# A change to a kernel

A Trainium2 kernel in raw Bass. Each change is traced through the code before it is run; then its result is given, and at the end why.

## The inputs

From the reference program:

~~~python
D_MODEL = 1024
BATCH = 1
SEQ = 1024
DEPTH = 2
DEC_BATCH = 8
DEC_SEQ = 1
PAST_LEN = 8192
PAGE_SIZE = 128
N_EVEN = (DEPTH + 1) // 2
N_ODD = DEPTH // 2
D_MIX = D_MODEL
D_HALF = D_MIX // 2
H_A = 4
DV_A = D_HALF // H_A
DK_A = DV_A // 2
GLA_RANK = 16
GLA_TAU = 16.0
H_B = 4
DV_B = D_HALF // H_B
DK_B = DV_B // 2
ROPE_BASE = 10000.0
H_C = 4
DK_C = D_HALF // H_C
DV_C = D_HALF // H_C
D_RG = D_HALF
RG_BLOCKS = 8
RG_BW = D_RG // RG_BLOCKS
RG_C = 8.0
CONV_W = 4
D_FF = (8 * D_MODEL + 3 * 256 - 1) // (3 * 256) * 256
CHUNK = 64
EPS = 1e-6
EVEN_SIZES = (H_A * DK_A, H_A * DK_A, H_A * DV_A, D_HALF, GLA_RANK,
              H_B * DK_B, H_B * DK_B, H_B * DV_B, D_HALF)
ODD_SIZES = (H_C * DK_C, H_C * DK_C, H_C * DV_C, H_C, H_C, H_C * DV_C, D_RG, D_RG)
D_IN_EVEN = sum(EVEN_SIZES)
D_IN_ODD = sum(ODD_SIZES)
kernel_name = "hybrid_gla_retnet_mlstm_rglru_step"
~~~

The reference program's inputs, by name, type and shape:

~~~text
x_prompt: float32 [1, 1024, 1024]
x_sample: float32 [8, 1, 1024]
state_gla: float32 [1, 8, 4, 64, 128]
state_ret: float32 [1, 8, 4, 64, 128]
state_mlstm_C: float32 [1, 8, 4, 128, 128]
state_mlstm_n: float32 [1, 8, 4, 128]
state_mlstm_m: float32 [1, 8, 4]
state_rglru_h: float32 [1, 8, 512]
state_rglru_conv: float32 [1, 8, 3, 512]
norm_mix: float32 [2, 1024]
norm_ffn: float32 [2, 1024]
norm_final: float32 [1024]
even_w_in: float32 [1, 1024, 3088]
even_w_lr: float32 [1, 16, 256]
even_b_lr: float32 [1, 256]
even_gn_gla: float32 [1, 512]
even_gn_ret: float32 [1, 512]
even_w_out: float32 [1, 1024, 1024]
odd_w_in: float32 [1, 1024, 3080]
ml_b_i: float32 [1, 4]
ml_b_f: float32 [1, 4]
odd_gn_ml: float32 [1, 512]
rg_conv_w: float32 [1, 4, 512]
rg_conv_b: float32 [1, 512]
rg_w_r: float32 [1, 8, 64, 64]
rg_b_r: float32 [1, 512]
rg_w_i: float32 [1, 8, 64, 64]
rg_b_i: float32 [1, 512]
rg_lam: float32 [1, 512]
odd_w_out: float32 [1, 1024, 1024]
ffn_w_up: float32 [2, 1024, 5632]
ffn_w_down: float32 [2, 2816, 1024]
~~~

## The kernel

This version passes the check below. Parts that the changes do not touch are left out, as marked.

~~~python
from contextlib import ExitStack
import numpy as np
import concourse.bass as bass
from concourse import mybir
F32 = mybir.dt.float32
F32R = mybir.dt.float32r
ALU = mybir.AluOpType
ACT = mybir.ActivationFunctionType
P = 128
D = 1024
KT = D // P
TP = 1024
NS = 8
NT = TP + NS
DFF = 2816
NF = DFF // P
NG = NF // 2
EPS = 1e-6
TAU = 16.0
HD = 128
DK = 64
# ... lines 22 to 25 left out
A, B = 0, 1
W = (512, 520)
C = 128
NC = 4
R0, R1, REF = 31, 95, 63
B_IN, B_OUT, B_FFN = 0, 24, 32
NB = B_FFN + 3 * NF
PC = {}
def _columns():
    at = 0
# ... lines 36 to 39 left out
        at += n
    return at
# ... lines 42 to 55 stand in the diff
                    add(("nrv", N_FFN[L, X]))
                add(("up", L, X, g, q))
                if q % 2:
                    add(("hh", L, X, g, q // 2))
                if q == 2:
                    add(("hl", L, X, g, 0))
                for s in at.get((g, q), ()):
# ... lines 63 to 71 stand in the diff
                        for s in at.get((g, 4), ()):
# ... lines 73 to 103 stand in the diff
            for ph in range(3):
                g, q = places[ph]
                at.setdefault((g + places[3][c], q), []).append((kind, X, c, ph))
        at.setdefault((places[0][0] + places[3][NC], places[0][1]), []).append((kind, X, NC, 0))
        return at
    def out(L, X, n, after):
        for m in range(KT):
            add(("out", L, X, m))
            if m:
                add(("xs", n, m - 1))
            for s in after.get(m, ()):
                add(s)
        add(("xs", n, KT - 1))
    def merge(*ds):
        at = {}
        for d in ds:
            for k, v in d.items():
                at.setdefault(k, []).extend(v)
        return at
    def mix(L, X):
        return [("mx", L, X, h) for h in range(8)]
# ... lines 125 to 166 left out
    at = {}
# ... lines 168 to 199 left out
        at = {}
# ... lines 201 to 207 left out
    def rows(X):
        return {(0, 0): [("r1", X, 0)], (0, 1): [("r1", X, 1)], (0, 2): [("r1", X, 2)], (1, 0): [("p1", X)]}
    projections(A, 4, recurrent(A))
    ffn(0, B, 5, merge(rows(A), scan("s1", A, ((0, 2), (0, 4), (1, 1), (1, 2, 4, 6, 8))),
                       {(9, 0): mix(1, A)[0:2], (9, 1): mix(1, A)[2:4], (9, 2): mix(1, A)[4:6], (9, 3): mix(1, A)[6:8]}))
    out(1, A, 6, {2: [("nrm", 5), ("nrv", 5)]})
# ... lines 214 to 227 stand in the diff
        it = order()
        self.u, self.bank, self.free, self.ev, self.evac = {}, {}, {}, {}, {}
        self.blocks, self.blk = [], {}
        used = [None] * 4
        count = {"D": 0, "A": 0}
        cur = 0
        n_units = 0
        src_first, src_end = [], []
        down = {}
        self.rs_end = {}
        rs_cur = {A: 0, B: 0}
        for x in it:
# ... lines 240 to 254 stand in the diff
            cur += nb
            self.u[x] = u
            self.bank[u] = b
            before = {"D": 0, "A": 0}
            for n in range(b, b + nb):
                if used[n] is not None:
                    e, c = self.ev[used[n]]
# ... lines 262 to 267 stand in the diff
            self.evac[x] = count[e]
            if k in ("sm", "in", "up"):
                rs_cur[X] = count[e]
            new = []
            if k == "sm":
                new = [("sm", x[1])]
            elif k == "in":
                new = [NB * x[1] + x[3]]
            elif k == "out":
                new = [NB * x[1] + B_OUT + x[3]]
# ... lines 278 to 292 stand in the diff
                    at = NB * x[1] + B_FFN + (8 + g * 6 if g < NG - 1 else 4 + (NG - 1) * 6)
                    new = [at, at + 1]
# ... lines 295 to 305 left out
        self.end = src_end
        self.n_units = n_units
        after = {}
# ... lines 309 to 318 left out
        assert sum(1 for x in out if x[0] == "w") == len(self.blocks)
    def done(self, x):
        return self.u[x] + 1
def build(nc, a, o):
    pl = Plan()
    ctx = ExitStack()
    with ctx:
        top = [nc.sbuf_base + (-nc.sbuf_base) % 64]
        def at(name, shape, dt, offset):
            return nc.alloc_sbuf_tensor_at(name, shape, dt, offset=offset, align_bytes=16)
# ... lines 329 to 335 left out
        U = KT * W[B] * 4
        RB = W[B] * 4
        rP, rQ, rSA, rSB = region(2 * U), region(2 * U), region(3 * U), region(3 * U)
        wreg = region(4 * 8192)
        wh = [at(f"wh{s}", [P, D], F32R, wreg + 8192 * s) for s in range(4)]
        wl = [at(f"wl{s}", [P, D], F32R, wreg + 8192 * s + 4096) for s in range(4)]
        wr = [at(f"wr{s}", [P, D], F32, wreg + 8192 * s + 4096) for s in range(4)]
        cc, par = sb("cc", NCC), sb("par", NPC)
        rs = [sb("rsA", W[A]), sb("rsB", W[B])]
# ... lines 345 to 350 left out
        xhA, xlA = at("xh0", [P, KT * W[A]], F32R, rP), at("xl0", [P, KT * W[A]], F32R, rP + U)
        xhB0, xlB0 = at("xh1", [P, KT * W[B]], F32R, rQ), at("xl1", [P, KT * W[B]], F32R, rQ + U)
# ... lines 353 to 358 stand in the diff
        hidh = at("hidh", [P, 4 * W[B]], F32R, rQ)
        hidl = at("hidl", [P, 4 * W[B]], F32R, rQ + 4 * RB)
        hf = at("hf", [P, 4 * W[B]], F32, rQ + 4 * RB)
# ... lines 362 to 364 left out
        for (L, X), b in sbase.items():
# ... lines 366 to 384 left out
        Pm, vtok, ktok, on = tw("Pm", 1024, 12800), tw("vtok", 1024, 16896), tw("ktok", 512, 20992), tw("on", 1024, 23040)
        GS = tw("GS", 512, 27136)
# ... lines 387 to 392 left out
        vb = at("vb", [P, 8], F32, mreg + 688)
# ... lines 394 to 429 left out
        ps = ctx.enter_context(nc.psum_tensor("ps", [P, 8, 512], F32))
        def sem(name):
            return ctx.enter_context(nc.semaphore(name))
        s_w = [sem(f"w{s}") for s in range(4)]
        x_in = [sem(f"x_in{m}") for m in range(KT)]
        s_rsw = [sem(f"rsw{n}") for n in range(2)]
        s_prep = [sem(f"prep{X}") for X in (A, B)]
        s_ret = [sem(f"ret{X}") for X in (A, B)]
        s_rgc = [sem(f"rgc{X}") for X in (A, B)]
        (s_const, s_par, s_warm, s_smp, s_smp1, s_odd, s_st0, s_ss0, s_st1, s_ss1, s_rgo, s_y) = (sem(n) for n in (
# ... lines 440 to 445 stand in the diff
            "si", "sr", "hh", "hl", "ga", "mh", "ml", "fin"))
        (s_lf, s_ln, s_lg, s_fx, s_cos, s_rot, s_glr) = (sem(n) for n in ("lf", "ln", "lg", "fx", "cos", "rot", "glr"))
        (s_sc, s_tr, s_kt, s_o, s_kv, s_p, s_m, s_on, s_st, s_var, s_e, s_tok, s_std, s_qk, s_F) = (sem(n) for n in (
            "sc", "tr", "kt", "o", "kv", "p", "m", "on", "st", "var", "e", "tok", "std", "qk", "F"))
        (s_qt, s_pk, s_km, s_kvs, s_sf, s_sn, s_qo, s_q1, s_qm, s_q2, s_qm2, s_q3, s_q4, s_qx) = (sem(n) for n in (
            "qt", "pk", "km", "kvs", "sf", "sn", "qo", "q1", "qm", "q2", "qm2", "q3", "q4", "qx"))
        (s_ra, s_rb, s_rp, s_rc, s_re, s_pt, s_pa, s_pw) = (sem(n) for n in (
            "ra", "rb", "rp", "rc", "re", "pt", "pa", "pw"))
        (s_bc, s_ty, s_kt1, s_in, s_o1, s_ar, s_my, s_pp, s_y1, s_v1, s_d, s_tk1, s_it, s_s1) = (sem(n) for n in (
            "bc", "ty", "kt1", "in", "o1", "ar", "my", "pp", "y1", "v1", "d", "tk1", "it", "s1"))
        (s_xc, s_lam, s_lam2, s_th, s_rat, s_rsq, s_ru) = (sem(n) for n in ("xc", "lam", "lam2", "th", "rat", "rsq", "ru"))
# ... lines 457 to 465 stand in the diff
            return t[:, j * W[X]:(j + 1) * W[X]]
        def cut(ap, X):
            return ap if X == A else ap.rearrange("p (c w) -> p c w", c=2)
        def bank(b, X, first=0, end=P):
# ... lines 470 to 472 left out
        def heads(t, X, first, n, lo, hi, e=slice(0, P)):
# ... lines 474 to 481 left out
        def source_ready(eng, n, m):
            X = NORMS[n][0]
# ... lines 484 to 492 stand in the diff
            return 16 if L == 0 else 36
        def side_by_side(s):
# ... lines 495 to 503 left out
        def _(sp):
# ... lines 505 to 522 left out
            def transfer(name, m=None):
# ... lines 524 to 584 left out
                elif name == "smp1out":
                    sp.wait_ge(s_sn1, NS)
                    sp.dma_start(o["ss_odd"].rearrange("b p n -> p b n"),
# ... lines 588 to 593 stand in the diff
                    sp.wait_ge(s_unit, pl.done(("out", 0, A, KT - 1)))
                sp.wait_ge(s_evd, pl.evac["in", 0, X, j])
# ... lines 596 to 599 left out
            def final(m):
                sp.wait_ge(s_fin, m + 2)
                src = x[A][:].rearrange("p (m t) -> p m t", m=KT)
                sp.dma_start(o["yT"][:, m:m + 2, 0:W[A]], src[:, m:m + 2, :]).then_inc(s_y, 16)
            def final_half(c):
                src = x[B][:].rearrange("p (m t) -> p m t", m=KT)
                for m in range(0, KT, 2):
                    sp.wait_ge(s_fin, KT * (1 + c) + m + 2)
                    sp.dma_start(o["yT"][:, m:m + 2, 512 + 260 * c:772 + 260 * c],
                                 src[:, m:m + 2, 260 * c:260 * c + 260]).then_inc(s_y, 16)
            for k, *v in pl.items:
                if k == "w":
                    weights(v[0])
                elif k == "dma":
# ... lines 614 to 619 stand in the diff
                    final_half(v[0])
            sp.wait_ge(s_st0, 16)
            sp.wait_ge(s_ss0, 16)
            sp.wait_ge(s_st1, 32)
            sp.wait_ge(s_ss1, 48)
# ... lines 625 to 627 left out
        def _(pe):
            started = set()
            def banks_free(u):
                ge(pe, s_evd, pl.free[u]["D"])
                ge(pe, s_eva, pl.free[u]["A"])
            def weights_ready(u):
                for n in pl.blk[u]:
                    pe.wait_ge(s_hi, n + 1)
                    if n < 3:
                        pe.wait_ge(s_lod, n + 1)
                    else:
                        pe.wait_ge(s_lo, n - 2)
# ... lines 640 to 648 stand in the diff
                s, b = pl.blk[u][0] % 4, pl.bank[u]
                sh, sl = src
# ... lines 651 to 685 left out
            def on_x(u, X, n, cols):
                fresh = None
                if n not in started:
                    started.add(n)
                    fresh = lambda k: x_tile_ready(n, k)
                dense(u, X, cols, split_of(n), fresh)
            def on_mix(u, L, X):
# ... lines 693 to 728 stand in the diff
                pe.wait_ge(s_acce, 6)
                pe.matmul(ps[:, 6, 0:260], ones, rs[B][:, 0:260], start=True, stop=False)
# ... lines 731 to 926 left out
            for it in pl.items:
                k, *v = it
                u = pl.u.get(it)
                if it == ("sm", 0, A):
# ... lines 931 to 936 stand in the diff
                    norm_half_first()
                elif k == "nx":
# ... lines 939 to 983 left out
        def _(act):
            def weights_hi(n):
                w = block_cols(n)
                act.wait_ge(s_w[n % 4], 16 * (n // 4 + 1))
                raw, hi = wr[n % 4][:, 0:w], wh[n % 4][:, 0:w]
                if w == KT * 16:
                    raw, hi, _ = side_by_side(n % 4)
                act.activation(hi, raw, ACT.Copy).then_inc(s_hi, 1)
# ... lines 992 to 1002 stand in the diff
                ge(act, s_acc, KT * (n - 1) + m - 1)
                act.activation(sq[m % 2][:, 0:W[X]], src, ACT.Square).then_inc(s_sq, 1)
            def x_first(m):
                act.wait_ge(x_in[m], 16)
                act.activation(tile(xhA, m, A), tile(xraw[A], m, A), ACT.Copy, scale=pcol("gmix0", m)).then_inc(s_xh, 1)
# ... lines 1008 to 1010 left out
            def half_square(c, m):
# ... lines 1012 to 1014 left out
                act.wait_ge(s_evd, pl.evac["dh", c, B, m])
                if c and m > 5:
                    act.wait_ge(s_nrme, 1)
# ... lines 1018 to 1023 stand in the diff
                if c == 0:
                    act.activation(rs[B][:, e], ps[:, 6, 0:260], ACT.Sqrt, bias=pcol("eps"), scale=1.0 / D).then_inc(s_rse, 1)
# ... lines 1026 to 1083 left out
            def mix_hi(L, X, h):
# ... lines 1085 to 1094 left out
                dst, src = tile(mixh[L, X], h, X), tile(vm[L, X], h, X)
                if L == 0 or h < 4:
                    act.activation(dst, src, ACT.Copy, scale=pcol(f"gn{L}", h)).then_inc(s_mh, 1)
                else:
                    act.activation(dst, src, ACT.Copy).then_inc(s_mh, 1)
            def hidden_gate(it, X, q):
                act.wait_ge(s_evd, pl.evac[it])
# ... lines 1102 to 1108 stand in the diff
                if i == 0:
                    act.wait_ge(s_ra, X + 1)
                    act.activation(BB[X][0:4, 0:W[X]], BB[X][0:4, 0:W[X]], ACT.Exp, scale=-1.0)
                    act.drain()
                    act.activation(BB[X][0:4, 0:W[X]], BB[X][0:4, 0:W[X]], ACT.Ln, bias=1.0).then_inc(s_rb, 1)
                elif i == 2 and X == B:
                    act.wait_ge(s_rc, 2)
                    act.activation(rsm[0:4, :], rsm[0:4, :], ACT.Exp).then_inc(s_re, 1)
            def mlstm_columns(X):
                act.wait_ge(s_pt, X + 1)
                src = ps[:, 4, :].rearrange("p (c r) -> p c r", c=NC)
# ... lines 1120 to 1174 left out
            for it in pl.items:
                k, *v = it
                if k == "w":
                    weights_hi(v[0])
                elif k == "x0":
# ... lines 1180 to 1185 stand in the diff
                    norm_half(v[0])
                elif k == "xs":
# ... lines 1188 to 1225 left out
        def _(pool):
            def weights_lo(n):
# ... lines 1228 to 1232 left out
                if w == KT * 16:
                    raw, hi, lo = side_by_side(n % 4)
                pool.tensor_tensor(lo, raw, hi.bitcast(F32), ALU.subtract).then_inc(s_lo, 1)
            def x_squares(n, m):
# ... lines 1237 to 1240 left out
                if m == 0:
                    ge(pool, s_evd, pl.rs_end[n])
# ... lines 1243 to 1248 stand in the diff
                    return
# ... lines 1250 to 1256 stand in the diff
            def rotate(X, q):
                j = (2, 3, 6, 7)[q]
                pool.wait_ge(s_prep[X], 64)
                pool.wait_ge(s_evd, pl.evac["in", 0, X, j])
# ... lines 1261 to 1331 left out
            def rows(X):
                pool.wait_ge(s_ra, X + 1)
                pool.memset(RW[X][:], 0.0)
                pool.tensor_copy(h3(sel[X][0:4, :]), bcast(ident[0:4, 0:4], P))
                pool.memset(vt[X][:].rearrange("p (h n) -> p h n", h=4)[:, :, HD:HD + 1], 1.0)
                pool.drain()
                pool.sem_inc(s_rp, 1)
# ... lines 1339 to 1355 left out
            for k, *v in pl.items:
                if k == "w":
# ... lines 1358 to 1363 stand in the diff
                    rotate(*v)
                elif k == "s0i":
# ... lines 1366 to 1382 left out
        def _(v):
            def by_rs(it, dst, X, scale=None):
                u = pl.u[it]
                v.wait_ge(s_unit, u + 1)
                src = bank(pl.bank[u], X)
                if scale is None:
                    mm = v.tensor_tensor(cut(dst, X), src, cut(rs[X][:], X), ALU.mult)
                else:
                    mm = v.scalar_tensor_tensor(cut(dst, X), src, scale, cut(rs[X][:], X), ALU.mult, ALU.mult)
# ... lines 1392 to 1398 stand in the diff
                if n == 1:
# ... lines 1400 to 1405 stand in the diff
                raw, hi, lo = wr[n][:, 0:w], wh[n][:, 0:w], wl[n][:, 0:w]
                if w == KT * 16:
                    raw, hi, lo = side_by_side(n)
                v.tensor_tensor(lo, raw, hi.bitcast(F32), ALU.subtract).then_inc(s_lod, 1)
# ... lines 1410 to 1562 left out
            def gla_sample_end(i):
# ... lines 1564 to 1572 left out
                else:
# ... lines 1574 to 1578 left out
                    v.tensor_tensor(osb[:], osb[:], ors[:], ALU.mult)
                    v.drain()
# ... lines 1581 to 1588 stand in the diff
                else:
                    v.tensor_tensor(lo, src, hi, ALU.subtract).then_inc(s_ml, 1)
            def accumulate(it, L, X, m):
# ... lines 1592 to 1594 left out
                v.wait_ge(s_unit, u + 1)
                t = cut(tile(x[X], m, X), X)
                v.tensor_tensor(t, bank(pl.bank[u], X), t, ALU.add).then_inc(s_evd, 1)
            def up(it, L, X, g, q, n):
                if q % 2 == 0:
# ... lines 1600 to 1605 stand in the diff
                    v.wait_ge(s_sr, n)
                    v.wait_ge(s_unit, u + 1)
                    t = (2 * (g % 2) + q // 2) * W[X]
                    v.tensor_tensor(cut(hf[:, t:t + W[X]], X), bank(pl.bank[u], X), cut(sq[q // 2][:, 0:W[X]], X),
                                    ALU.mult).then_inc(s_evd, 1)
# ... lines 1611 to 1614 left out
            def rows(X, i):
# ... lines 1616 to 1875 left out
            for it in pl.items:
# ... lines 1877 to 1879 left out
                elif k == "x0":
# ... lines 1881 to 1886 stand in the diff
                    norm_half_first()
# ... lines 1888 to 1966 left out
    half = DK // 2
# ... lines 1968 to 1980 left out
    blocks, small = [], []
    for L in range(2):
# ... lines 1983 to 2000 left out
        up, dn = i["ffn_w_up"][L], i["ffn_w_down"][L]
# ... lines 2002 to 2015 left out
    for L in range(2):
# ... lines 2017 to 2081 left out
    return tuple(np.ascontiguousarray(x) for x in out)
~~~

## The check

Each version is built for the chip and then run in the instruction-level simulator with its race detector on. The run must end, and the outputs must be finite and agree with the reference within bounds. A version can fail by a data race, a semaphore race, a deadlock, NaN or inf, wrong values, a read of memory that it has not written, or a refusal by the build. The simulator fills memory that was never written with NaN and refuses most reads of bytes that still belong to an earlier tile.

## Change 1, to the kernel above

~~~diff
--- before.py
+++ after.py
@@ -42,14 +42,18 @@
 NPC = _columns()
 CC_ID, CC_ONE, CC_MASK, NCC = 0, 128, 256, 384
 NORMS = ((A, "gmix0"), (B, "gmix0"), (A, "gffn0"), (A, "gmix1"), (B, "gffn0"), (B, "gmix1"), (A, "gffn1"),
-         (A, None), (B, "gffn1"), (B, None))
+         (B, "gffn1"), (A, None), (B, None))
+LAST = 7
 IN1 = (12, 13, 14, 15, 20, 21, 22, 23, 0, 1, 2, 3, 4, 5, 6, 7, 8, 9, 10, 11, 16, 17, 18, 19)
 N_IN = {(0, A): 0, (0, B): 1, (1, A): 3, (1, B): 5}
-N_FFN = {(0, A): 2, (0, B): 4, (1, A): 6, (1, B): 8}
+N_FFN = {(0, A): 2, (0, B): 4, (1, A): 6, (1, B): 7}
+PIECE = (0, 1, 4, 5, 6, 7, 3)
+PSTEP = (0, 0, 1, 1, 2, 2, 3)
+PAIRS = ((0, 2), (4, 6), (6, 8), (3, 4))
 def order():
     it = []
     add = it.append
-    def ffn(L, X, n_next, at, halves=False):
+    def ffn(L, X, n_next, at):
         for g in range(NG):
             for q in range(4):
                 if g == 0 and q == 0 and (L, X) in ((0, A), (1, B)):
@@ -63,9 +67,13 @@
                     add(s)
                 if g == 0 and q == 0 and (L, X) in ((0, A), (1, B)):
                     add(("nrm", N_FFN[L, X]))
+            for s in at.get((g, "end"), ()):
+                add(s)
             if g:
                 for m in range(KT):
                     add(("down", L, X, g - 1, m))
+                    for s in at.get((g, "down", m), ()):
+                        add(s)
                     if m == 1:
                         add(("hl", L, X, g, 1))
                     if m == 3:
@@ -73,31 +81,55 @@
                             add(s)
             else:
                 add(("hl", L, X, g, 1))
-        if halves:
-            for c in range(2):
-                for m in range(KT):
-                    add(("dh", c, X, m))
-                    if m:
-                        add(("xe", c, m - 1))
-                    if c and m == 2:
-                        add(("ne", 0))
-                    if c and m == 4:
-                        add(("nr",))
-                    if c and m == 6:
-                        add(("nx", 4))
-                add(("xe", c, KT - 1))
-            add(("nx", 5))
-            add(("nx", 6))
-            add(("nx", 7))
-            add(("fe", 0))
-            add(("ne", 1))
-            add(("fe", 1))
-            return
         for m in range(KT):
             add(("down", L, X, NG - 1, m))
-            if m:
+            for s in at.get((NG, "down", m), ()):
+                add(s)
+            if m and n_next:
                 add(("xs", n_next, m - 1))
-        add(("xs", n_next, KT - 1))
+        if n_next:
+            add(("xs", n_next, KT - 1))
+    def last_ffn(at):
+        for f in range(NF):
+            g, kk = f // 2, f % 2
+            for i in range(7):
+                add(("sp", f, i))
+                if i == 1 and f and (kk or f == 2):
+                    add(("hl", 1, B, (f - 1) // 2, (f - 1) % 2))
+                for s in at.get((f, i), ()):
+                    add(s)
+            add(("hh", 1, B, g, kk))
+            if f + 2 < NF:
+                add(("wq", f + 2))
+            elif f + 2 == NF:
+                add(("wd", NG - 1))
+            if kk and g:
+                for m in range(KT):
+                    add(("down", 1, B, g - 1, m))
+                    if m == 1:
+                        add(("hl", 1, B, g, 1))
+                    for s in at.get((f, "down", m), ()):
+                        add(s)
+                if g + 1 < NG:
+                    add(("wd", g))
+        for c in range(2):
+            for m in range(KT):
+                add(("dh", c, B, m))
+                if m:
+                    add(("xe", c, m - 1))
+                if c and m == 2:
+                    add(("ne", 0))
+                if c and m == 4:
+                    add(("nr",))
+                if c and m == 6:
+                    add(("nx", 4))
+            add(("xe", c, KT - 1))
+        add(("nx", 5))
+        add(("nx", 6))
+        add(("nx", 7))
+        add(("fe", 0))
+        add(("ne", 1))
+        add(("fe", 1))
     def scan(kind, X, places):
         at = {}
         for c in range(NC):
@@ -214,14 +246,57 @@
     projections(B, 6, merge({1: [("dma", "rgB")]}, recurrent(B)))
     add(("dma", "oddB"))
     add(("dma", "rgout"))
-    ffn(1, A, 7, merge(rows(B), scan("s1", B, ((0, 2), (0, 4), (1, 0), (1, 2, 3, 4, 5))),
-                       {(6, 1): [("dma", "smp1")], (6, 2): [("u0",)], (7, 0): [("u1",)]},
-                       {p: [("us", 2 * i), ("us", 2 * i + 1)] for i, p in enumerate(((7, 2), (7, 4), (8, 1), (8, 3)))},
-                       {(8, 4): [("ue", 0), ("dma", "smp1out")], (9, 0): [("ue", 1)], (9, 2): mix(1, B)[0:2],
-                        (9, 3): mix(1, B)[2:4], (9, 4): mix(1, B)[4:6], (10, 0): mix(1, B)[6:8]}))
-    out(1, B, 8, {2: [("nrm", 7), ("nrv", 7)], 3: [("fin", 0), ("fin", 1)], 4: [("fo", 0), ("fin", 2), ("fin", 3)],
-                  5: [("fo", 2), ("fin", 4), ("fin", 5)], 6: [("fo", 4), ("fin", 6), ("fin", 7)], 7: [("fo", 6)]})
-    ffn(1, B, 9, {}, halves=True)
+    outs = []
+    for m in range(KT):
+        outs.append(("out", 1, B, m))
+        if m:
+            outs.append(("xs", LAST, m - 1))
+    outs += [("xs", LAST, KT - 1), ("wd", 0), ("lnw",)]
+    ffn(1, A, None, merge(rows(B), scan("s1", B, ((0, 2), (0, 4), (1, 0), (1, 2, 3, 4, 5))),
+                          {(6, 1): [("dma", "smp1")], (6, 2): [("u0",)], (7, 0): [("u1",)]},
+                          {p: [("us", 2 * i), ("us", 2 * i + 1)] for i, p in enumerate(((7, 2), (7, 4), (8, 1), (8, 3)))},
+                          {(8, 2): mix(1, B)[4:6], (8, 4): [("ue", 0), ("dma", "smp1out")], (9, 0): [("ue", 1)] + mix(1, B)[6:8],
+                           (9, 1): mix(1, B)[0:2], (9, 2): mix(1, B)[2:4], (9, "end"): outs,
+                           (9, "down", 2): [("nrm", LAST)], (9, "down", 3): [("nrv", LAST)],
+                           (9, "down", 6): [("xn", 0)], (9, "down", 7): [("xn", 1)],
+                           (10, 0): [("xn", 2), ("xn", 3), ("xh", 0)], (10, 1): [("xn", 4), ("xn", 5)],
+                           (10, 2): [("xn", 6), ("xn", 7), ("xh", 1)], (10, 3): [("xt", 0), ("xt", 1)], (10, "end"): [("wq", 0)],
+                           (10, "down", 1): [("xh", 3), ("xh", 2)], (10, "down", 3): [("xt", 2), ("xl", 0)],
+                           (10, "down", 4): [("xh", 4), ("xl", 1)], (10, "down", 5): [("xh", 5), ("wS", 0)],
+                           (10, "down", 6): [("wH", 0, 0), ("xl", 2), ("xh", 6)],
+                           (10, "down", 7): [("wq", 1), ("wH", 0, 1), ("xl", 3)], (NG, "down", 0): [("wH", 0, 2), ("xl", 4)],
+                           (NG, "down", 1): [("wH", 0, 3), ("xl", 5)], (NG, "down", 2): [("xl", 6)],
+                           (NG, "down", 5): [("wS", 1)]}))
+    at = {(0, i): [("wH", 1, i - 1)] for i in (1, 2, 3, 4)}
+    for f in range(2, NF):
+        if f == 2 or f % 2 == 0:
+            at.setdefault((f - 1, 3), []).append(("wS", f))
+            for j, i in enumerate((4, 5, 6)):
+                at.setdefault((f - 1, i), []).append(("wH", f, j))
+            at.setdefault((f, 0) if f == 2 else (f - 1, "down", 0), []).append(("wH", f, 3))
+        elif f == 3:
+            at.setdefault((2, 3), []).append(("wS", f))
+            for j, i in enumerate((4, 5, 6)):
+                at.setdefault((2, i), []).append(("wH", f, j))
+            at.setdefault((3, 0), []).append(("wH", f, 3))
+        else:
+            at.setdefault((f - 2, "down", 3), []).append(("wS", f))
+            for j, m in enumerate((4, 5, 6, 7)):
+                at.setdefault((f - 2, "down", m), []).append(("wH", f, j))
+    at.setdefault((0, 5), []).append(("wD", 0, 0))
+    at.setdefault((0, 6), []).append(("wD", 0, 1))
+    for g in range(1, NG):
+        f = 2 * g + 2 if g + 1 < NG else 2 * g + 1
+        at.setdefault((f, 3), []).append(("wD", g, 0))
+        at.setdefault((f, 5), []).append(("wD", g, 1))
+    for m in range(KT):
+        at.setdefault((4 + m, 2), []).append(("xs", 8, m))
+    at.setdefault((12, 4), []).extend([("nrm", 8), ("nrv", 8)])
+    for m in range(0, KT, 2):
+        at.setdefault((14 + m // 2, 1), []).append(("fin", m))
+        at.setdefault((14 + m // 2, 4), []).append(("fin", m + 1))
+        at.setdefault((14 + m // 2, 6), []).append(("fo", m))
+    last_ffn(at)
     return it
 class Plan:
     def __init__(self):
@@ -240,15 +315,14 @@
             k = x[0]
             if k == "xs" and x[2] == 0:
                 self.rs_end[x[1]] = rs_cur[NORMS[x[1]][0]]
-            if k not in ("sm", "in", "z", "out", "up", "down", "dh", "rg", "s1"):
+            if k not in ("sm", "in", "z", "out", "up", "down", "dh", "rg", "s1", "sp"):
                 continue
             if k == "s1" and not (x[3] == 2):
                 continue
             u = n_units
             n_units += 1
-            X = {"sm": 2, "in": 2, "z": 1, "out": 2, "up": 2, "down": 2, "dh": 2, "rg": 1, "s1": 1}[k]
-            X = x[X]
-            nb = 1 if k == "dh" else 2 if X == B or k == "s1" else 1
+            X = B if k == "sp" else x[{"sm": 2, "in": 2, "z": 1, "out": 2, "up": 2, "down": 2, "dh": 2, "rg": 1, "s1": 1}[k]]
+            nb = 1 if k in ("dh", "sp") else 2 if X == B or k == "s1" else 1
             if nb == 2 and cur % 2:
                 cur += 1
             b = cur % 4
@@ -262,6 +336,17 @@
                     before[e] = max(before[e], c)
                 used[n] = u
             self.free[u] = before
+            if k == "sp":
+                i = x[2]
+                if i == 0:
+                    count["A"] += 1
+                    self.ev[u] = ("A", count["A"])
+                else:
+                    self.ev[u] = ("D", count["D"] + (0, 1, 2, 5, 3, 4, 6)[i])
+                    if i == 6:
+                        count["D"] += 6
+                self.evac[x] = self.ev[u][1]
+                continue
             e = "A" if k == "rg" else "D"
             count[e] += 1
             self.ev[u] = (e, count[e])
@@ -278,15 +363,8 @@
             elif k == "up":
                 g, q = x[3], x[4]
                 new = [NB * x[1] + B_FFN + (0 if g == 0 else 4 + (g - 1) * 6) + q]
-            elif k == "dh":
-                g = NG - 1
-                if x[1:] == (0, B, 0):
-                    new = [NB + B_FFN + 4 + g * 6, NB + B_FFN + 5 + g * 6]
-                    down["dh"] = [len(self.blocks), len(self.blocks) + 1]
-                else:
-                    for n in down["dh"]:
-                        src_end[n] = u
-                    self.blk[u] = down["dh"]
+            elif k == "dh" or k == "down" and x[1:3] == (1, B):
+                continue
             elif k == "down":
                 g = x[3]
                 if x[4] == 0:
@@ -353,6 +431,30 @@
         xhB, xlB = at("xh2", [P, KT * W[B]], F32R, rSA + U), at("xl2", [P, KT * W[B]], F32R, rSA + 2 * U)
         xraw = [at("xr0", [P, KT * W[A]], F32, rSB), at("xr1", [P, KT * W[B]], F32, rQ + U)]
         x = [at("xA", [P, KT * W[A]], F32, rQ + U), at("xB", [P, KT * W[B]], F32, rSA)]
+        Q = W[B] // 2
+        qat = [rSA + U + 4 * KT // 2 * Q * n for n in range(8)] + [rSB + 2 * U + 4 * KT // 2 * Q * n for n in range(4)]
+        qat += [rSB + 4 * KT // 2 * Q * n for n in range(2)]
+        xq = at("xq", [P, 4 * KT // 2 * Q], F32, qat[0])
+        lo_at = (qat[0], qat[2], qat[4], qat[1], qat[3], qat[5], qat[6])
+        hi_at = tuple(qat[7:14])
+        xqr = [xq[:, n * KT // 2 * Q:(n + 1) * KT // 2 * Q] if n < 4 else at(f"xqr{i}", [P, KT // 2 * Q], F32, lo_at[i])[:]
+               for i, n in enumerate((0, 2, 4, 1, 3, 5, 6))]
+        xql = [at(f"xql{i}", [P, KT // 2 * Q], F32R, lo_at[i]) for i in range(7)]
+        xqh = [at(f"xqh{i}", [P, KT // 2 * Q], F32R, hi_at[i]) for i in range(7)]
+        wset = ((rP, rP + 16384), (wreg + 16384, wreg))
+        wqr = [at(f"wqr{s}", [P, 4096], F32, wset[s][0]) for s in range(2)]
+        wql = [at(f"wql{s}", [P, 4096], F32R, wset[s][0]) for s in range(2)]
+        wqh = [at(f"wqh{s}", [P, 4096], F32R, wset[s][1]) for s in range(2)]
+        dbase = rSB + 2 * 4 * KT // 2 * Q
+        dat = (dbase, dbase + 8192, rP, rP + 8192)
+        dwh = [at(f"dwh{s}", [P, D], F32R, dat[s]) for s in range(4)]
+        dwl = [at(f"dwl{s}", [P, D], F32R, dat[s] + 4096) for s in range(4)]
+        dwr = [at(f"dwr{s}", [P, D], F32, dat[s] + 4096) for s in range(4)]
+        def dslot(g, i, t):
+            return t[i if g < NG - 1 else 2 + i]
+        gsum = at("gsum", [P, W[B]], F32, dbase + 16384)
+        p1, usum = at("p1", [P, Q], F32, dbase + 16384 + RB), at("usum", [P, Q], F32, dbase + 16384 + RB + 4 * Q)
+        assert dbase + 16384 + 2 * RB <= rSB + 2 * U
         def split_of(n):
             X = NORMS[n][0]
             return (xhA, xlA) if X == A else (xhB0, xlB0) if n == 1 else (xhB, xlB)
@@ -440,6 +542,10 @@
             "const", "par", "warm", "smp", "smp1_in", "odd", "st0", "ss0", "st1", "ss1", "rgo", "yout"))
         (s_hi, s_lo, s_unit, s_evd, s_eva, s_xh, s_xl, s_sq, s_acc, s_nrm, s_nq) = (sem(n) for n in (
             "whi", "wlo", "unit", "evd", "eva", "xh", "xl", "sq", "acc", "nrm", "nq"))
+        s_wq = [sem(f"wq{s}") for s in range(2)]
+        s_wd = [sem(f"wd{s}") for s in range(2)]
+        (s_wsum, s_qhi, s_qlo, s_dhi, s_dlo, s_xn, s_xqh, s_xql, s_gsi, s_hm) = (sem(n) for n in (
+            "wsum", "qhi", "qlo", "dhi", "dlo", "xn", "xqh", "xql", "gsi", "hm"))
         (s_lod, s_sq0, s_acc0, s_sqe, s_acce, s_nrme, s_rse) = (sem(n) for n in (
             "wlod", "sq0", "acc0", "sqe", "acce", "nrme", "rse"))
         (s_si, s_sr, s_hh, s_hl, s_ga, s_mh, s_ml, s_fin) = (sem(n) for n in (
@@ -457,9 +563,13 @@
         (s_u1, s_u2, s_u3, s_u4, s_u5, s_u6, s_u7, s_u8, s_uo, s_pk1, s_km1, s_kv1, s_sf1, s_sn1, s_ux) = (sem(n) for n in (
             "u1", "u2", "u3", "u4", "u5", "u6", "u7", "u8", "uo", "pk1", "km1", "kv1", "sf1", "sn1", "ux"))
         ident, ones, mask = (cc[:, n:n + 128] for n in (CC_ID, CC_ONE, CC_MASK))
-        XI = {0: 0, 1: 1, 2: 2, 3: 3, 4: 4, 5: 5, 6: 6, 8: 7}
+        XI = {0: 0, 1: 1, 2: 2, 3: 3, 4: 4, 5: 5, 6: 6}
+        XH = (0, 1, 3, 2, 4, 5, 6)
+        XQ = tuple(XH.index(i) for i in range(7))
         FI = {(0, A): 0, (0, B): 1, (1, A): 2, (1, B): 3}
         MI = {(0, A): 0, (0, B): 8, (1, A): 16, (1, B): 24}
+        def mixed(L, X, h):
+            return MI[L, X] + ((h + 4) % 8 if (L, X) == (1, B) else h) + 1
         def pcol(name, j=0, p=P):
             return par[0:p, PC[name] + j:PC[name] + j + 1]
         def tile(t, j, X):
@@ -484,9 +594,8 @@
             if n < 2:
                 eng.wait_ge(x_in[m], 16 * (n + 1))
                 return tile(xraw[X], m, X)
-            unit = {2: ("out", 0, A, m), 4: ("out", 0, B, m), 6: ("out", 1, A, m), 8: ("out", 1, B, m),
-                    3: ("down", 0, A, NG - 1, m), 5: ("down", 0, B, NG - 1, m), 7: ("down", 1, A, NG - 1, m),
-                    9: ("down", 1, B, NG - 1, m)}[n]
+            unit = {2: ("out", 0, A, m), 4: ("out", 0, B, m), 6: ("out", 1, A, m), 7: ("out", 1, B, m),
+                    3: ("down", 0, A, NG - 1, m), 5: ("down", 0, B, NG - 1, m), 8: ("down", 1, A, NG - 1, m)}[n]
             eng.wait_ge(s_evd, pl.evac[unit])
             return tile(x[X], m, X)
         def small_cols(L):
@@ -588,6 +697,26 @@
                                  Cs[:].rearrange("p (b n) -> p b n", b=NS)).then_inc(s_ss1, 16)
                     sp.dma_start(o["n_s"], nin[:]).then_inc(s_ss1, 16)
                     sp.dma_start(o["m_all"], ms[0:4, 0:9]).then_inc(s_ss1, 16)
+            def weight_set(f):
+                if f == 0:
+                    sp.wait_ge(s_unit, pl.done(("up", 1, A, NG - 1, 3)))
+                elif f == 1:
+                    sp.wait_ge(s_unit, pl.done(("down", 1, A, NG - 2, KT - 1)))
+                else:
+                    sp.wait_ge(s_unit, pl.done(("sp", f - 2, 6)))
+                b = NB + B_FFN + (2 * f if f < 2 else 4 + (f // 2 - 1) * 6 + 2 * (f % 2))
+                for i in range(2):
+                    sp.dma_start(wqr[f % 2][:, i * D:(i + 1) * D], a["wblk"][b + i]).then_inc(s_wq[f % 2], 16)
+            def down_blocks(g):
+                if g == 0:
+                    sp.wait_ge(s_unit, pl.done(("out", 1, B, KT - 1)))
+                elif g < NG - 1:
+                    sp.wait_ge(s_unit, pl.done(("down", 1, B, g - 1, KT - 1)))
+                else:
+                    sp.wait_ge(s_unit, pl.done(("sp", NF - 2, 6)))
+                b = NB + B_FFN + (8 + g * 6 if g < NG - 1 else 4 + (NG - 1) * 6)
+                for i in range(2):
+                    sp.dma_start(dslot(g, i, dwr)[:], a["wblk"][b + i]).then_inc(s_wd[i], 16)
             def swapped(X, q):
                 j = (2, 3, 6, 7)[q]
                 if X == B:
@@ -614,6 +743,10 @@
                     transfer(*v)
                 elif k == "rs":
                     swapped(*v)
+                elif k == "wq":
+                    weight_set(v[0])
+                elif k == "wd":
+                    down_blocks(v[0])
                 elif k == "fo":
                     final(v[0])
                 elif k == "fe":
@@ -640,9 +773,9 @@
             def x_tile_ready(n, k):
                 pe.wait_ge(s_xh, KT * XI[n] + k + 1)
                 pe.wait_ge(s_xl, KT * XI[n] + k + 1)
-            def mix_tile_ready(n, k):
-                pe.wait_ge(s_mh, n + k + 1)
-                pe.wait_ge(s_ml, n + k + 1)
+            def mix_tile_ready(L, X, k):
+                pe.wait_ge(s_mh, mixed(L, X, k))
+                pe.wait_ge(s_ml, mixed(L, X, k))
             def dense(u, X, cols, src, ready):
                 weights_ready(u)
                 banks_free(u)
@@ -693,36 +826,61 @@
                 fresh = None
                 if (L, X) not in started:
                     started.add((L, X))
-                    fresh = lambda k: mix_tile_ready(MI[L, X], k)
+                    fresh = lambda k: mix_tile_ready(L, X, k)
                 dense(u, X, P, (mixh[L, X], mixl[L, X]), fresh)
+            def product(u, f, i):
+                pe.wait_ge(s_qhi, 4 * f + PSTEP[i] + 1)
+                pe.wait_ge(s_qlo, 4 * f + PSTEP[i] + 1)
+                if f == 0:
+                    pe.wait_ge(s_xqh, XQ[i] + 1)
+                    pe.wait_ge(s_xql, i + 1)
+                banks_free(u)
+                b = pl.bank[u]
+                for k in range(KT // 2):
+                    w, e = slice(PIECE[i] * 512 + k * P, PIECE[i] * 512 + (k + 1) * P), slice(k * Q, (k + 1) * Q)
+                    for wt, xt, first, end in ((wqh[f % 2], xqh[i], k == 0, False), (wqh[f % 2], xql[i], False, False),
+                                               (wql[f % 2], xqh[i], False, k == KT // 2 - 1)):
+                        mm = pe.matmul(ps[:, b, 0:Q], wt[:, w], xt[:, e], start=first, stop=end)
+                mm.then_inc(s_unit, 1)
+            def down_weights(u, L, X, g, k):
+                if (L, X) == (1, B):
+                    return dslot(g, k, dwh), dslot(g, k, dwl)
+                s = pl.blk[u][k] % 4
+                return wh[s], wl[s]
+            def down_ready(u, L, X, g):
+                if (L, X) == (1, B):
+                    pe.wait_ge(s_dhi, 2 * g + 2)
+                    pe.wait_ge(s_dlo, 2 * g + 2)
+                else:
+                    weights_ready(u)
+                pe.wait_ge(s_hh, FI[L, X] * NF + 2 * g + 2)
+                pe.wait_ge(s_hl, FI[L, X] * NF + 2 * g + 2)
             def down(u, L, X, g, m):
                 if m == 0:
-                    weights_ready(u)
-                    pe.wait_ge(s_hh, FI[L, X] * NF + 2 * g + 2)
-                    pe.wait_ge(s_hl, FI[L, X] * NF + 2 * g + 2)
+                    down_ready(u, L, X, g)
                 banks_free(u)
                 b = pl.bank[u]
                 for k in range(2):
-                    s, w = pl.blk[u][k] % 4, slice(m * P, (m + 1) * P)
+                    hi, lo_ = down_weights(u, L, X, g, k)
+                    w = slice(m * P, (m + 1) * P)
                     t = (2 * (g % 2) + k) * W[X]
-                    for wt, xt, first, end in ((wh[s], hidh, k == 0, False), (wh[s], hidl, False, False),
-                                               (wl[s], hidh, False, k == 1)):
+                    for wt, xt, first, end in ((hi, hidh, k == 0, False), (hi, hidl, False, False),
+                                               (lo_, hidh, False, k == 1)):
                         for c, lo, n in pieces(X):
                             mm = pe.matmul(ps[:, b + c, 0:n], wt[:, w], xt[:, t + lo:t + lo + n], start=first, stop=end)
                 mm.then_inc(s_unit, 1)
             def down_half(u, c, m):
                 g = NG - 1
                 if (c, m) == (0, 0):
-                    weights_ready(u)
-                    pe.wait_ge(s_hh, FI[1, B] * NF + 2 * g + 2)
-                    pe.wait_ge(s_hl, FI[1, B] * NF + 2 * g + 2)
+                    down_ready(u, 1, B, g)
                 banks_free(u)
                 b = pl.bank[u]
                 for k in range(2):
-                    s, w = pl.blk[u][k] % 4, slice(m * P, (m + 1) * P)
+                    hi, lo_ = down_weights(u, 1, B, g, k)
+                    w = slice(m * P, (m + 1) * P)
                     t = (2 * (g % 2) + k) * W[B] + 260 * c
-                    for wt, xt, first, end in ((wh[s], hidh, k == 0, False), (wh[s], hidl, False, False),
-                                               (wl[s], hidh, False, k == 1)):
+                    for wt, xt, first, end in ((hi, hidh, k == 0, False), (hi, hidl, False, False),
+                                               (lo_, hidh, False, k == 1)):
                         mm = pe.matmul(ps[:, b, 0:260], wt[:, w], xt[:, t:t + 260], start=first, stop=end)
                 mm.then_inc(s_unit, 1)
             def norm_half_first():
@@ -931,6 +1089,8 @@
                     first_units(u)
                 elif it == ("in", 0, A, 0):
                     pass
+                elif k == "sp":
+                    product(u, *v)
                 elif k == "dh":
                     down_half(u, v[0], v[2])
                 elif it == ("ne", 0):
@@ -992,11 +1152,9 @@
             def x_split(n, m):
                 X, g = NORMS[n]
                 src = source_ready(act, n, m)
-                if g:
+                if g and n != LAST:
                     if n == 4:
                         act.wait_ge(s_ss0, 16)
-                    if n == 8:
-                        act.wait_ge(s_ss1, 48)
                     act.activation(tile(split_of(n)[0], m, X), src, ACT.Copy, scale=pcol(g, m)).then_inc(s_xh, 1)
                 if n == 1:
                     act.wait_ge(s_acc0, KT)
@@ -1018,6 +1176,29 @@
                 elif m > 1:
                     act.wait_ge(s_acce, 6 * c + m - 1)
                 act.activation(half_of(c, m), tile(x[B], m, B)[:, e], ACT.Square).then_inc(s_sqe, 1)
+            def quarter_hi(i):
+                act.wait_ge(s_xn, (1, 2, 4, 3, 2, 3, 5)[i])
+                act.activation(xqh[i][:], xqr[i], ACT.Copy).then_inc(s_xqh, 1)
+            def set_hi(f, j):
+                if j in (0, 3):
+                    act.wait_ge(s_wq[f % 2], 32 * (f // 2 + 1))
+                else:
+                    act.wait_ge(s_wsum, f + 1)
+                if (f, j) == (1, 0):
+                    act.wait_ge(s_unit, pl.done(("down", 1, A, NG - 1, KT - 1)))
+                e = slice(512 * PAIRS[j][0], 512 * PAIRS[j][1])
+                act.activation(wqh[f % 2][:, e], wqr[f % 2][:, e], ACT.Copy).then_inc(s_qhi, 1)
+            def down_hi(g, k):
+                act.wait_ge(s_wd[k], 16 * (g + 1))
+                act.activation(dslot(g, k, dwh)[:], dslot(g, k, dwr)[:], ACT.Copy).then_inc(s_dhi, 1)
+            def first_product(it, f, i):
+                act.wait_ge(s_unit, pl.u[it] + 1)
+                if f:
+                    act.wait_ge(s_evd, pl.evac["sp", f - 1, 4])
+                act.activation(p1[:], ps[:, pl.bank[pl.u[it]], 0:Q], ACT.Copy).then_inc(s_eva, 1)
+            def gate_sum(f):
+                act.wait_ge(s_evd, pl.evac["sp", f, 4])
+                act.activation(gsum[:], gsum[:], ACT.Silu).then_inc(s_gsi, 1)
             def norm_half(c):
                 e = slice(260 * c, 260 * c + 260)
                 act.wait_ge(s_nrme, c + 1)
@@ -1102,7 +1283,10 @@
                 t = sq[q // 2][:, 0:W[X]]
                 act.activation(t, t, ACT.Silu).then_inc(s_si, 1)
             def hidden_hi(L, X, g, k):
-                act.wait_ge(s_evd, pl.evac["up", L, X, g, 2 * k + 1])
+                if (L, X) == (1, B):
+                    act.wait_ge(s_hm, 2 * g + k + 1)
+                else:
+                    act.wait_ge(s_evd, pl.evac["up", L, X, g, 2 * k + 1])
                 t = slice((2 * (g % 2) + k) * W[X], (2 * (g % 2) + k + 1) * W[X])
                 act.activation(hidh[:, t], hf[:, t], ACT.Copy).then_inc(s_hh, 1)
             def rows(X, i):
@@ -1180,6 +1364,18 @@
                     x_first(v[0])
                 elif k == "q0x":
                     x_first_square(v[0])
+                elif k == "lnw":
+                    act.activation(vb[:, 0:1], pcol("eps"), ACT.Ln)
+                elif k == "xh":
+                    quarter_hi(v[0])
+                elif k == "wH":
+                    set_hi(*v)
+                elif k == "wD":
+                    down_hi(*v)
+                elif k == "sp" and v[1] == 0:
+                    first_product(it, *v)
+                elif k == "sp" and v[1] == 4:
+                    gate_sum(v[0])
                 elif k == "xe":
                     half_square(*v)
                 elif k == "ne":
@@ -1243,6 +1439,19 @@
                     pool.tensor_copy(rs[X][:], t).then_inc(s_acc, 1)
                 else:
                     pool.tensor_tensor(rs[X][:], rs[X][:], t, ALU.add).then_inc(s_acc, 1)
+            def set_lo(f, j):
+                pool.wait_ge(s_qhi, 4 * f + j + 1)
+                pool.wait_ge(s_wsum, f + 1)
+                for n in range(*PAIRS[j]):
+                    e = slice(512 * n, 512 * n + 512)
+                    last = pool.tensor_tensor(wql[f % 2][:, e], wqr[f % 2][:, e], wqh[f % 2][:, e].bitcast(F32), ALU.subtract)
+                last.then_inc(s_qlo, 1)
+            def down_lo(g, k):
+                pool.wait_ge(s_dhi, 2 * g + k + 1)
+                hi, lo, raw = (dslot(g, k, t) for t in (dwh, dwl, dwr))
+                for e in (slice(0, 512), slice(512, 1024)):
+                    last = pool.tensor_tensor(lo[:, e], raw[:, e], hi[:, e].bitcast(F32), ALU.subtract)
+                last.then_inc(s_dlo, 1)
             def half_squares(c, m):
                 e = slice(260 * c, 260 * c + 260)
                 if m > (3 if c else 5):
@@ -1250,7 +1459,7 @@
                 pool.drain()
                 pool.wait_ge(s_sqe, KT * c + m + 1)
                 if m == 0:
-                    pool.wait_ge(s_evd, pl.evac["up", 1, B, NG - 1, 2])
+                    pool.wait_ge(s_xn, 2)
                     pool.tensor_copy(rs[B][:, e], half_of(c, 0)).then_inc(s_acce, 1)
                 else:
                     pool.tensor_tensor(rs[B][:, e], rs[B][:, e], half_of(c, m), ALU.add).then_inc(s_acce, 1)
@@ -1358,6 +1567,10 @@
                     weights_lo(v[0])
                 elif k == "xs":
                     x_squares(*v)
+                elif k == "wH":
+                    set_lo(*v)
+                elif k == "wD":
+                    down_lo(*v)
                 elif k == "xe":
                     half_squares(*v)
                 elif k == "rot":
@@ -1392,7 +1605,7 @@
                 mm.then_inc(s_evd, 1)
             def x_split(n, m):
                 X, g = NORMS[n]
-                if not g:
+                if not g or n == LAST:
                     return
                 src = source_ready(v, n, m)
                 v.wait_ge(s_xh, KT * XI[n] + m + 1)
@@ -1400,6 +1613,65 @@
                     v.wait_ge(s_sq, m + 1)
                 v.scalar_tensor_tensor(tile(split_of(n)[1], m, X), src, pcol(g, m),
                                        tile(split_of(n)[0], m, X).bitcast(F32), ALU.mult, ALU.subtract).then_inc(s_xl, 1)
+            def scaled(m):
+                kh, k = m // 4, m % 4
+                half = KT // 2 * Q
+                dst = xq[:, 2 * half * kh:2 * half * (kh + 1)].rearrange("p (t c) -> p t c", t=2)[:, :, k * Q:(k + 1) * Q]
+                mm = v.scalar_tensor_tensor(dst, cut(tile(x[B], m, B), B), pcol("gffn1", m), cut(rs[B][:], B), ALU.mult, ALU.mult)
+                if k == 3:
+                    mm.then_inc(s_xn, 1)
+            def quarter_sum(i):
+                v.drain()
+                b11, b12, b21, b22 = xqr[0], xqr[3], xqr[1], xqr[4]
+                if i == 0:
+                    v.tensor_tensor(xqr[5], b22, b12, ALU.subtract)
+                    v.drain()
+                    v.tensor_tensor(b12, b12, b11, ALU.subtract).then_inc(s_xn, 1)
+                elif i == 1:
+                    v.tensor_tensor(xqr[2], b22, xqr[3], ALU.subtract).then_inc(s_xn, 1)
+                else:
+                    v.tensor_tensor(xqr[6], xqr[2], b21, ALU.subtract).then_inc(s_xn, 1)
+            def quarter_lo(i):
+                v.drain()
+                v.wait_ge(s_xqh, XQ[i] + 1)
+                v.tensor_tensor(xql[i][:], xqr[i], xqh[i][:].bitcast(F32), ALU.subtract).then_inc(s_xql, 1)
+            def set_sums(f):
+                a11, a12, a21, a22, s2, s1, s4, s3 = (wqr[f % 2][:, 512 * n:512 * n + 512] for n in range(8))
+                v.drain()
+                v.wait_ge(s_wq[f % 2], 32 * (f // 2 + 1))
+                v.tensor_tensor(s1, a21, a22, ALU.add)
+                v.tensor_tensor(s3, a11, a21, ALU.subtract)
+                v.drain()
+                v.tensor_tensor(s2, s1, a11, ALU.subtract)
+                v.drain()
+                v.tensor_tensor(s4, a12, s2, ALU.subtract).then_inc(s_wsum, 1)
+            def products_sum(it, f, i):
+                if i == 0:
+                    return
+                u = pl.u[it]
+                src = ps[:, pl.bank[u], 0:Q]
+                t = (2 * (f // 2 % 2) + f % 2) * W[B]
+                v.drain()
+                if i == 1:
+                    v.wait_ge(s_eva, pl.evac["sp", f, 0])
+                v.wait_ge(s_unit, u + 1)
+                if i == 1:
+                    v.tensor_tensor(gsum[:, 0:Q], src, p1[:], ALU.add).then_inc(s_evd, 1)
+                elif i == 2:
+                    v.tensor_tensor(usum[:], src, p1[:], ALU.add).then_inc(s_evd, 1)
+                elif i == 3:
+                    v.tensor_tensor(p1[:], src, usum[:], ALU.add)
+                elif i == 4:
+                    v.tensor_tensor(gsum[:, Q:2 * Q], src, p1[:], ALU.add).then_inc(s_evd, 1)
+                elif i == 5:
+                    v.tensor_tensor(usum[:], src, usum[:], ALU.add).then_inc(s_evd, 1)
+                    v.drain()
+                    v.tensor_tensor(hf[:, t + Q:t + 2 * Q], ps[:, pl.bank[pl.u["sp", f, 3]], 0:Q], usum[:], ALU.add).then_inc(s_evd, 1)
+                else:
+                    v.tensor_tensor(hf[:, t:t + Q], usum[:], src, ALU.subtract).then_inc(s_evd, 1)
+                    v.drain()
+                    v.wait_ge(s_gsi, f + 1)
+                    v.tensor_tensor(hf[:, t:t + 2 * Q], hf[:, t:t + 2 * Q], gsum[:], ALU.mult).then_inc(s_hm, 1)
             def weights_lo(n):
                 w = block_cols(n)
                 v.wait_ge(s_hi, n + 1)
@@ -1581,8 +1853,7 @@
                     v.tensor_tensor(heads(vm[0, B], B, 0, 8, 512, 520), osb[:].rearrange("p (b h) -> p h b", b=NS),
                                     heads(gt[0, B], B, 0, 8, 512, 520), ALU.mult).then_inc(s_qx, 1)
             def mix_lo(L, X, h):
-                n = MI[L, X] + h + 1
-                v.wait_ge(s_mh, n)
+                v.wait_ge(s_mh, mixed(L, X, h))
                 src, hi, lo = tile(vm[L, X], h, X), tile(mixh[L, X], h, X).bitcast(F32), tile(mixl[L, X], h, X)
                 if L == 0 or h < 4:
                     v.scalar_tensor_tensor(lo, src, pcol(f"gn{L}", h), hi, ALU.mult, ALU.subtract).then_inc(s_ml, 1)
@@ -1600,6 +1871,8 @@
                     v.drain()
                     if (L, X, g, q) == (1, A, 0, 0):
                         v.wait_ge(s_rgo, 64)
+                    if (L, X, g, q) == (1, A, NG - 1, 0):
+                        v.wait_ge(s_acc, KT * LAST)
                     by_rs(it, sq[q // 2][:, 0:W[X]], X)
                 else:
                     u = pl.u[it]
@@ -1881,6 +2154,16 @@
                     x_first(z[0])
                 elif k == "q0x":
                     x_first_square(z[0])
+                elif k == "xn":
+                    scaled(z[0])
+                elif k == "xt":
+                    quarter_sum(z[0])
+                elif k == "xl":
+                    quarter_lo(z[0])
+                elif k == "wS":
+                    set_sums(z[0])
+                elif k == "sp":
+                    products_sum(it, *z)
                 elif k == "dh":
                     accumulate_half(it, z[0], z[2])
                 elif k == "nr":
~~~

### Trace

1. Hunks in order.
- NORMS swaps entries 7 and 8, LAST=7, and PIECE, PSTEP and PAIRS are new.
- `order()`: `halves` is gone, `last_ffn` adds `sp`, `wq`, `wd`, `wS`, `wH`, `wD`, ffn(1,A) adds `xn`, `xt`, `xh`, `xl`, and out(1,B) moves into ffn(1,A) at (9,"end").
- Plan: `sp` units take one bank each; down/dh of (1,B) take no blocks.
- Buffers: `xq`, `xqh`, `xql`, `wq*`, `dw*`, `gsum`, `p1`, `usum` lie over rSA, rSB, rP and wreg.
- Semaphores: wq, wd, wsum, qhi, qlo, dhi, dlo, xn, xqh, xql, gsi, hm.
- SP: two loaders. PE: `product`, down weights. ACT: `x_split` loses the s_ss1 wait; new hi casts. Pool: new lo casts; half_squares waits s_xn. DVE: scaling, sums, combinations; mix order.

2. Layout. W[B]=520, so U=16640, Q=260 and a quarter is 4160 bytes. qat 0..7 fill rSA+U to rSA+3U exactly. qat 8..11 fill rSB+2U to rSB+3U, and qat 12..13 fill rSB to rSB+8320. dbase+16384+2*2080 ends at rSB+28864, below 33280. x[B] keeps rSA to rSA+U. No new buffers overlap each other except raw and lo, which share on purpose.

3. Is the seven-product algebra right? `scaled` puts kh=0 into slots 0,1 (B11,B12) and kh=1 into slots 2,3 (B21,B22). xqr maps i to slots (0,2,4,1,3,5,6), so b11=xqr[0], b12=xqr[3], b21=xqr[1], b22=xqr[4]. `xt` gives T3=b22-b12, T1=b12-b11, T2=b22-T1, T4=T2-b21. Weights give s1=a21+a22, s2=s1-a11, s4=a12-s2, s3=a11-a21. PIECE pairs A11·B11, A12·B21, S2·T2, S1·T1, S4·B22, S3·T3, A22·T4. The sums: gate left = P1+P2, U2=P1+S2T2, gate right = U2+S1T1+S4B22, up right = U2+S3T3+S1T1, up left = U2+S3T3-A22T4. This is the Winograd form, so the values agree.

4. Do the activation counts match? s_xn rises at m=3 (1), m=7 (2), and xt 0,1,2 (3,4,5). quarter_hi waits (1,2,4,3,2,3,5): T2 at 4, T1 and T3 at 3, T4 at 5. XH order is 0,1,3,2,4,5,6, the order of the items. xl 0 comes after xt 2, so no lo overwrites a raw still needed by a sum. Counts close.

5. PSUM. For sp f the DVE increments are i=1:+1, i=2:+2, i=4:+3, i=5:+4 then +5, i=6:+6. Plan gives (0,1,2,5,3,4,6), so product 3's bank is held until its second read. Four banks rotate, and units 3,4,5,6 sit in four distinct banks. The next i=0, where no down units stand between, needs +5, which DVE issues at i=5 without needing that unit. No cycle. s_eva for p1 is counted by `count["A"]`, and `first_product` waits the previous i=4, the last reader of p1.

6. Weight set 0. SP waits for up(1,A,10,3), the last reader of xhA/xlA at rP. Set 1: raw sits in slots 2,3. Legacy blocks are 4+96+32+132+66=330, so down g=10 holds blocks 328,329, slots 0,1, and g=9 holds slots 2,3. Raw waits for down g=9, and hi in slots 0,1 waits for `done(("down",1,A,NG-1,KT-1))`. For f=2, SP waits sp(0,6); for f=21, sp(19,6). PAIRS steps 0..3 agree with PSTEP. `set_lo` waits s_wsum before overwriting A11. These are ordered.

7. Down weights. g=0 waits out(1,B,7); g=1 waits down g=0; g=9 waits down g=8; g=10 goes to rP after sp(20,6), the last use of set 0. s_wd[k] rises 16 per g from one transfer at a time. down_ready waits 2g+2 on both casts.

8. Hidden tiles. hl(0,0) at f=1, hl(0,1) at f=2, hl(1,0) at f=3, hl(1,1) in f=3's down loop, and g=10 likewise at f=21. Each is issued before its down. hf slot g%2 is rewritten only after DVE accumulated down g-2, which waited for PE. hidh is behind s_hm. Closed.

9. sq and rs. s_acc reaches 56 after n=7, and up(1,A,10,0) waits KT*LAST=56 before writing sq. half_squares overwrites rs[B] after s_xn 2, set by the last `scaled`, which reads rs[B]. Good. mixed(1,B,h) gives 1..8 for order 4,5,6,7,0,1,2,3, as issued; the waits in `mix_hi` are left out.

10. Waits that left with removed lines. In ACT `x_split` the old code had `if n == 8: act.wait_ge(s_ss1, 48)` just before writing `split_of(8)[0]`, xh2 at rSA+U. DVE wrote xl2 at rSA+2U only after s_xh, so it inherited the wait. s_ss1 counts three stores: ss_odd out of Cs, n_s out of nin, m_all out of ms. Who now stands between those stores and the reuse of rSA+U to rSA+3U?

11. The new first writers are `scaled(0..7)` on DVE (slots 0..3), `quarter_sum` (slots 4..6) and `quarter_hi(0)` on ACT (slot 7). `scaled` has no wait at all; `quarter_hi` waits only s_xn. Nothing printed between `("dma","smp1out")` at (8,4) and ("xn",0) at (9,"down",6) waits s_ss1. The remaining printed wait is SP's `sp.wait_ge(s_ss1, 48)` at the very end. SP issues later DMAs; whether their waited counts cover these stores is not traced here.

12. Is Cs in that region? Its allocation is left out. Cs is viewed as (b n) with NS=8. The old wait sat inside `if g:` directly before the rSA+U write, and the twin `if n == 4: act.wait_ge(s_ss0, 16)` survives for the same buffer. rP holds xhA/xlA, rQ holds hidden tiles and x[A], and wreg holds weights at that time; xhB/xlB at rSA+U onward are no longer read after B's projections. This points strongly at the store's source lying there, though the printed lines do not prove it.

13. A DMA read of that source against DVE writes would be a write-after-read pair without a wait for `s_ss1`. Values may well be right, as the writes come more than a group later, but that wait is missing.

14. Weighing. Algebra, counts, banks and weight slots close. The one gap is the dropped s_ss1 wait before rSA+U is rewritten by `scaled`. The forecast is a data race between the ss_odd store and `xq`, with uncertainty from the unseen placement of Cs.

Verdict before the run: it fails with a data race (chance of passing: 40 in 100).

### Result

The version failed with a semaphore race.

~~~text
SemaphoreRace: SP (I-1174) increments semaphore 145:wd0 from 160 to 176 and is not ordered after Activation (I-20442)'s wait for it >= 160, which can be met by SP (I-1171) (incremented it to 160) and also by this update: on hardware the wait may pass after either.
~~~

## Trying a fix

On `wd0`, `down_blocks(9)` brings 160 and `down_blocks(10)` brings 176; the Activation wait for 160 is in `down_hi(9, 0)`. Blocks 1 to 9 wait for PE's previous down group, which itself waited on `s_dhi`, so they come after the earlier casts. The last block waits only for `("sp", NF - 2, 6)`. That unit uses no down weights, and down group 9 runs after product 21. So the second transfer is ordered neither after the wait nor after the first transfer's completion. The new `else` branch set this off, for `wd1` too. SP needs an edge from both casts of group 9: `s_dhi` at 20. Waiting for PE's first unit of group 9 would also order it, but later than needed. `s_wq` is sound: `product` waits for its set's casts before SP reloads it.

~~~diff
--- before.py
+++ after.py
@@ -715,4 +715,5 @@
                 else:
                     sp.wait_ge(s_unit, pl.done(("sp", NF - 2, 6)))
+                    sp.wait_ge(s_dhi, 2 * (NG - 1))
                 b = NB + B_FFN + (8 + g * 6 if g < NG - 1 else 4 + (NG - 1) * 6)
                 for i in range(2):
~~~

Ten groups with two casts each make `s_dhi` 20, and each cast follows its own `s_wd` wait, so both increments to 176 come after the waits for 160. The casts stand at (20, 3) and (20, 5), and SP issued their loads earlier, so no cycle forms. No buffer or count changes. The remaining risk is a data race over the dropped `s_ss1` wait, if the store's source likely lies under `xq`. Chance of passing: 77 in 100.

The patched version passed the check.

The run confirms the added `s_dhi` wait: the check passes, though the patched version was not run on a chip. It cures the fault, since SP now loads group 10 after both casts of group 9. Given up is that load's overlap with uncast group 9, although rP is separate memory. The forecast's `s_ss1` risk guessed at left-out lines; the run shows no race there. An edge from both casts was not the only choice: an SP wait for `s_wd[0]` and `s_wd[1]` at 160 would also be safe by the rule below, since the later increments would follow those that the casts' waits counted; it was not run.

## Why change 1 failed

The rule for a wait for at least a count of DMA increments decides: an increment that a wait did not count must be ordered after the wait or after the increments it counted. Before the change these blocks were numbered in the common ring, where `s_w[n % 4]` counts loads; SP's left-out `weights` likely waited for earlier users. By the Trainium skill's DMA page, engines finish independently, so group 10's early completions could fill the count and ACT cast bytes that group 9's load had not yet replaced.

The trace in hindsight. Step 7 went wrong. It said "s_wd[k] rises 16 per g from one transfer at a time" and, in the same step, placed the g=10 load after sp(20,6). The two fit only if group 9's load has completed, or ACT has passed its g=9 waits, by then. Its reason for that load concerned only the memory in rP, never the semaphore. Placing `at.setdefault((f, 3), []).append(("wD", g, 0))` at g=9, f=20, and asking which wait of sp(20,6) includes `s_dhi` 20 or the `s_wd` counts of 160, would have shown that none does.

Steps 10 to 14 made the lost `act.wait_ge(s_ss1, 48)` the finding. The patched version also lacks that wait before `scaled` and passes, so the check finds no race there; what orders the store or keeps its source elsewhere is not printed. "Points strongly" in step 12 was an inference about where `Cs` lies, and step 14's forecast rested on it. Step 14's claim that the counts close is false, because it carries over step 7's error. Step 2 is also wrong that only raw and lo buffers overlap: group 10's down slots lie over `wqr[0]` and `wql[0]` at `rP`, a reuse that the wait for sp(20,6) orders. Step 9's 1..8 leaves out the 24 that `MI[1, B]` adds; the order it gives holds.

To carry over. For each DMA load in a series that shares one counting semaphore, check that the event that gates it follows the consumer's wait for the previous count, or follows the completion of the loads which that wait counted, and not only that the destination bytes are free.
